# A change to a kernel

A Trainium2 kernel in Tile. Each change is traced through the code before it is run; then its result is given, and at the end why.

## The inputs

From the reference program:

~~~python
D_MODEL = 1024
BATCH = 1
SEQ = 2048
DEPTH = 1
DEC_BATCH = 1
DEC_SEQ = 256
PAST_LEN = 128
MIX_WIDTH = D_MODEL
MLA_HEADS = 8
QK_NOPE_DIM = 64
QK_ROPE_DIM = 32
V_HEAD_DIM = 64
Q_LORA_RANK = 256
KV_LORA_RANK = 128
KV_A_DIM = KV_LORA_RANK + QK_ROPE_DIM
QK_HEAD_DIM = QK_NOPE_DIM + QK_ROPE_DIM
MLA_WIDTH = MLA_HEADS * V_HEAD_DIM
ROPE_THETA = 10000.0
Q_BLOCK = 128
SSD_HEADS = 8
SSD_HEAD_DIM = 64
SSD_WIDTH = SSD_HEADS * SSD_HEAD_DIM
SSD_GROUPS = 2
HEADS_PER_GROUP = SSD_HEADS // SSD_GROUPS
D_STATE = 128
D_CONV = 5
CHUNK = 128
CONV_DIM = SSD_WIDTH + 2 * SSD_GROUPS * D_STATE
D_IN_PROJ = Q_LORA_RANK + KV_A_DIM + SSD_WIDTH + CONV_DIM + 2 * SSD_HEADS
IN_SPLITS = [Q_LORA_RANK,
             Q_LORA_RANK + KV_A_DIM,
             Q_LORA_RANK + KV_A_DIM + SSD_WIDTH,
             Q_LORA_RANK + KV_A_DIM + SSD_WIDTH + CONV_DIM]
D_FF = -(-8 * D_MODEL // (3 * 256)) * 256
EPS = 1e-6
kernel_name = 'hymba_mla_ssd_bidir_encoder'
~~~

The reference program's inputs, by name, type and shape:

~~~text
x_prompt: float32 [1, 2048, 1024]
x_sample: float32 [1, 256, 1024]
attn_norm_g: float32 [1, 1024]
w_in: float32 [1, 1024, 1968]
q_a_norm_g: float32 [1, 256]
w_q_b: float32 [1, 256, 768]
kv_a_norm_g: float32 [1, 128]
w_kv_b: float32 [1, 128, 1024]
conv_w: float32 [1, 5, 1024]
conv_b: float32 [1, 1024]
dt_bias: float32 [1, 2, 8]
a_log: float32 [1, 2, 8]
d_skip: float32 [1, 8]
ssd_norm_g: float32 [1, 512]
attn_out_norm_g: float32 [1, 512]
w_out: float32 [1, 1024, 1024]
ffn_norm_g: float32 [1, 1024]
w_gate: float32 [1, 1024, 2816]
w_up: float32 [1, 1024, 2816]
w_down: float32 [1, 2816, 1024]
final_norm_g: float32 [1024]
~~~

## The kernel

This version passes the check below. Parts that the changes do not touch are left out, as marked.

~~~python
import math
from collections import deque
from contextlib import ExitStack
import numpy as np
import concourse.bass as bass
import concourse.tile as tile
from concourse import mybir
from concourse._compat import with_exitstack
F32 = mybir.dt.float32
F32R = mybir.dt.float32r
I32 = mybir.dt.int32
AF = mybir.ActivationFunctionType
# ... lines 13 to 15 left out
DRAM = bass.MemoryType.DRAM
P = 128
D = 1024
KD = D // P
NH = 8
NOPE, ROPE, VD = 64, 32, 64
QKD = NOPE + ROPE
QL, KVL = 256, 128
SH, SP, NG, NST = 8, 64, 2, 128
SW = SH * SP
# ... lines 26 to 28 left out
NF = FF // P
# ... lines 30 to 35 left out
def hymba_kernel(ctx: ExitStack, tc: tile.TileContext, io, seqs, dbg=None):
    nc = tc.nc
    T = sum(x.shape[0] for x, _ in seqs)
    NT = T // P
    tile_src, tile_dst, tile_pos, seq_tiles = [], [], [], []
    for x, y in seqs:
        first = len(tile_src)
        n = x.shape[0] // P
        seq_tiles.append((first, n))
        for i in range(n):
            tile_src.append(x[i * P:(i + 1) * P, :])
            tile_dst.append(y[i * P:(i + 1) * P, :])
            tile_pos.append(i)
    def blocks(size):
        out = []
        for first, n in seq_tiles:
            for i in range(0, n, size):
                out.append((first + i, min(size, n - i)))
# ... lines 54 to 56 left out
    base = ctx.enter_context(tc.tile_pool(name="base", bufs=1))
    mixer = ExitStack()
    const = mixer.enter_context(tc.tile_pool(name="const", bufs=1))
    dram = ctx.enter_context(tc.tile_pool(name="dram", bufs=1, space=DRAM))
    later = []
    def cload(name, shape, src, pool=const, now=False):
        t = pool.tile(shape, F32, name=name)
        later.append(lambda: nc.sync.dma_start(t, src))
        if now:
            later.pop()()
        return t
    ident = cload("ident", [P, P], io["c_mats"][:, 0, :], base, True)
    g_attn = cload("g_attn", [P, KD], io["attn_norm_g"], now=True)
    cm = cload("cm", [P, 5, P], io["c_mats"][:, 1:, :])
    m_le, m_gt, m_ge, m_lt, m_one = (cm[:, i, :] for i in range(5))
    g_ffn = cload("g_ffn", [P, KD], io["ffn_norm_g"], base)
    g_q = cload("g_q", [P, 2], io["q_a_norm_g"])
    g_kv = cload("g_kv", [P, 1], io["kv_a_norm_g"])
    cw = cload("cw", [P, KD, NTAP], io["conv_w"])
    cb = cload("cb", [P, KD], io["conv_b"])
    rows = cload("rows", [P, 40], io["c_rows"].to_broadcast([P, 40]))
    dtb, alog, dskip = rows[:, 0:16], rows[:, 16:32], rows[:, 32:40]
    dtall = const.tile([P, NT, 16], F32, name="dtall")
# ... lines 80 to 86 stand in the diff
    d_off = dram.tile([4, 2 * NT, SH, P], F32, name="d_off")
    d_x2 = [dram.tile([P, D], F32, name=f"d_x2{i}") for i in range(NT)]
    def f(t):
        return t.bitcast(F32)
    def pool(stack, name, bufs, **kw):
        return stack.enter_context(tc.tile_pool(name=name, bufs=bufs, reuse_waits="tile", **kw))
    def mm3(ps, wh, wl, xh, xl, start, stop):
        nc.tensor.matmul(ps, wh, xh, start=start, stop=False)
        nc.tensor.matmul(ps, wh, xl, start=False, stop=False)
        nc.tensor.matmul(ps, wl, xh, start=False, stop=stop)
    def split_w(hi, lo, raw, eng="pool"):
        if eng == "pool":
            nc.gpsimd.tensor_scalar(hi, raw, 1.0, 0.0, op0=ALU.mult, op1=ALU.add)
        elif eng == "act":
            nc.scalar.activation(hi, raw, AF.Copy)
        else:
            nc.vector.tensor_copy(hi, raw)
        nc.vector.tensor_tensor(lo, raw, f(hi), op=ALU.subtract)
    def split_ps(hi, lo, ps, g=None):
        if g is None:
            nc.scalar.activation(hi, ps, AF.Copy)
            nc.vector.tensor_tensor(lo, ps, f(hi), op=ALU.subtract)
        else:
            nc.scalar.activation(hi, ps, AF.Copy, scale=g)
            nc.vector.scalar_tensor_tensor(lo, ps, g, f(hi), op0=ALU.mult, op1=ALU.subtract)
    def rsqrt(pool, ss, n, width, name):
        ms = pool.tile([P, n], F32, name="rs_ms", tag="rs_ms")
        y = pool.tile([P, n], F32, name="rs_y", tag="rs_y")
        u = pool.tile([P, n], F32, name="rs_u", tag="rs_u")
        nc.vector.tensor_scalar(ms, ss, 1.0 / width, EPS, op0=ALU.mult, op1=ALU.add)
        nc.vector.tensor_scalar(y.bitcast(I32), ms.bitcast(I32), -0.5, MAGIC, op0=ALU.mult, op1=ALU.add)
        for _ in range(3):
            nc.vector.scalar_tensor_tensor(u, y, -0.5, y, op0=ALU.mult, op1=ALU.mult)
            nc.vector.tensor_tensor(u, u, ms, op=ALU.mult)
            nc.vector.scalar_tensor_tensor(y, u, 1.5, y, op0=ALU.add, op1=ALU.mult)
        return y
    banks = pool(ctx, "banks", 1, space=PSUM)
    cycles = {"m": ["ma", "mb"], "t": ["ta", "ta", "tb"]}
    def bank(tag):
        if tag in cycles:
            cycles[tag].append(cycles[tag].pop(0))
            tag = cycles[tag][-1]
        return banks.tile([P, 512], F32, name=f"bank_{tag}", tag=tag, bufs={"ma": 2, "mb": 2, "ta": 2, "tb": 1, "o": 1}[tag])
    hpool = ExitStack()
    hp = pool(hpool, "h", 2, side="right")
    with ExitStack() as ph:
# ... lines 133 to 135 left out
        sb = pool(ph, "a_sb", 2)
# ... lines 137 to 141 left out
        def load_w(dst_hi, dst_lo, src, n):
            raw = sb.tile([P, 2, 512], F32, name="raw", tag="kq", bufs=5)
# ... lines 144 to 146 left out
        def x_rows(t0, nt, room=None):
            ss = sb.tile([P, nt], F32, name="ss", tag="ss")
# ... lines 149 to 168 left out
        def rope(src, nh, pos, name):
# ... lines 170 to 176 left out
            nc.gpsimd.tensor_tensor(a, v, cosb, op=ALU.mult)
            nc.gpsimd.tensor_tensor(b, v, sinb, op=ALU.mult)
            nc.gpsimd.tensor_tensor(v[:, :, 0, :], a[:, :, 0, :], b[:, :, 1, :], op=ALU.subtract)
            nc.gpsimd.tensor_tensor(v[:, :, 1, :], a[:, :, 1, :], b[:, :, 0, :], op=ALU.add)
        def latent(t0, i, hT, ssl):
            hT, c = hT[i // 2], slice(i % 2 * P, (i % 2 + 1) * P)
            ps = bank("m")
            for k in range(KD):
                mm3(ps[:, :WA], hT[:, 0, k, c], hT[:, 1, k, c], wa[:, 0, k, :], wa[:, 1, k, :], k == 0, k == KD - 1)
            lat = sb.tile([P, WA], F32, name="lat", tag="lat", bufs=4)
            nc.scalar.activation(lat, ps[:, :WA], AF.Copy)
            junk2 = sb.tile([P, QL], F32, name="junk2", tag="junk2", bufs=1)
            nc.scalar.activation(junk2, lat[:, :QL], AF.Square, accum_out=ssl[:, 0, i:i + 1])
            nc.scalar.activation(junk2[:, :KVL], lat[:, QL:QL + KVL], AF.Square, accum_out=ssl[:, 1, i:i + 1])
            nc.vector.tensor_copy(dtall[:, t0 + i, :], lat[:, QL + KVL + ROPE:])
            rope(lat[:, QL + KVL:QL + KVL + ROPE].rearrange("p (h r) -> p h r", h=1), 1, tile_pos[t0 + i], "k")
            return lat
        def gate(t0, i, hT):
            hT, c = hT[i // 2], slice(i % 2 * P, (i % 2 + 1) * P)
            ps = bank("m")
            for k in range(KD):
                mm3(ps, hT[:, 0, k, c], hT[:, 1, k, c], wz[:, 0, k, :], wz[:, 1, k, :], k == 0, k == KD - 1)
            z = sb.tile([P, SW], F32, name="z", tag="z")
            nc.scalar.activation(z, ps, AF.Silu)
            nc.sync.dma_start(d_z[t0 + i], z)
        def latent_turn(t0, nt, lats, ssl):
            n = nt * P
            rq = rsqrt(sb, ssl[:, 0, :], nt, QL, "q")
            rk = rsqrt(sb, ssl[:, 1, :], nt, KVL, "k")
            for i in range(nt):
                nc.vector.tensor_scalar(lats[i][:, :QL], lats[i][:, :QL], rq[:, i:i + 1], None, op0=ALU.mult)
                nc.vector.tensor_scalar(lats[i][:, QL:QL + KVL], lats[i][:, QL:QL + KVL], rk[:, i:i + 1], None, op0=ALU.mult)
            lT = sb.tile([P, 2, 3, 512], F32R, name="lT", tag="lT", bufs=1)
            for j in (2, 0, 1):
                ps = bank("t")
                for i in range(nt):
                    nc.tensor.transpose(ps[:, i * P:(i + 1) * P], lats[i][:, j * P:(j + 1) * P], ident)
                split_ps(lT[:, 0, j, :n], lT[:, 1, j, :n], ps[:, :n], g_q[:, j:j + 1] if j < 2 else g_kv[:, 0:1])
            ps = bank("t")
            for i in range(nt):
# ... lines 217 to 223 stand in the diff
            ps = bank("m")
            c = slice(p * P, (p + 1) * P)
            mm3(ps[:, :n], wk[:, 0, 0, c], wk[:, 1, 0, c], lT[:, 0, 2, :n], lT[:, 1, 2, :n], True, True)
            ks = sb.tile([P, 2, 512], F32R, name="kq", tag="kq", bufs=5)
            split_ps(ks[:, 0, :n], ks[:, 1, :n], ps[:, :n])
            nc.sync.dma_start(d_k[p][:, :, t0 * P:t0 * P + n], f(ks)[:, :, :n])
        def vals(t0, i, lT):
            c = slice(i * P, (i + 1) * P)
            ps = bank("m")
            mm3(ps, lT[:, 0, 2, c], lT[:, 1, 2, c], wk[:, 0, 1, :], wk[:, 1, 1, :], True, True)
# ... lines 234 to 237 left out
        def queries(t0, i, lT, qs):
            c = slice(i * P, (i + 1) * P)
            q = sb.tile([P, NH, QKD], F32, name="q", tag="q", bufs=4)
            for j in range(2):
                ps = bank("m")
                s = slice(j * 384, (j + 1) * 384)
                for k in range(2):
                    mm3(ps[:, :384], lT[:, 0, k, c], lT[:, 1, k, c], wq[:, 0, k, s], wq[:, 1, k, s], k == 0, k == 1)
                nc.scalar.activation(q[:, j * 4:(j + 1) * 4, :], ps[:, :384].rearrange("p (h d) -> p h d", h=4), AF.Copy, scale=SCALE)
            rope(q[:, :, NOPE:], NH, tile_pos[t0 + i], "q")
            qs[i] = q
        def query_turn(t0, nt, qs, h):
            n = nt * P
            ps = bank("t")
            for i in range(nt):
                nc.tensor.transpose(ps[:QKD, i * P:(i + 1) * P], qs[i][:, h, :], ident)
            qst = sb.tile([P, 2, 512], F32R, name="kq", tag="kq", bufs=5)[:QKD]
            split_ps(qst[:, 0, :n], qst[:, 1, :n], ps[:QKD, :n])
            nc.sync.dma_start(d_q[h][:, :, t0 * P:t0 * P + n], f(qst)[:, :, :n])
        def load_pair(w, src, n, k):
            load_w(w[:, 0, k:k + 2, :], w[:, 1, k:k + 2, :], src[:, k:k + 2, :], n)
        def load_rest():
            for k in range(0, KD, 2):
                load_pair(wz, io["w_z"], SW, k)
            load_w(wk[:, 0], wk[:, 1], io["w_kv"], 512)
            for j in range(2):
                s = slice(j * 384, (j + 1) * 384)
                load_w(wq[:, 0, :, s], wq[:, 1, :, s], io["w_q"][:, :, s], 384)
        bl = blocks(4)[::-1]
        with tc.manual_schedule(engines={mybir.EngineType.DVE}):
            room = sb.tile([P, 3, D], F32, name="room", tag="lT", bufs=1) if bl[0][1] < 4 else None
            xs, hT = x_rows(*bl[0], room), new_hT(bl[0][1])
            for k in range(0, KD, 2):
                load_pair(wa, io["w_a"], WA, k)
                x_turn(xs, bl[0][1], hT, k)
                x_turn(xs, bl[0][1], hT, k + 1)
        load_rest()
        for job in later:
            job()
        todo = deque()
        for b, (t0, nt) in enumerate(bl):
# ... lines 279 to 284 stand in the diff
            for i in range(nt):
                lats.append(latent(t0, i, hT, ssl))
                for _ in range(4 if i else 0):
                    if todo:
                        todo.popleft()()
            while todo:
                todo.popleft()()
            if nxt:
                for j, t in enumerate(hT):
                    nc.sync.dma_start(d_hT[t0 + 2 * j], f(t))
                xs = x_rows(*nxt)
            gates = deque(lambda i=i: gate(t0, i, hT) for i in range(nt))
            for i in range(nt // 2 if b else nt):
                gates.popleft()()
            lT = latent_turn(t0, nt, lats, ssl)
            qs = {}
            work = [lambda i=i: queries(t0, i, lT, qs) for i in range(nt)]
            work += [lambda p=p: keys(t0, nt, lT, p) for p in range(NH // 2)]
            work += [lambda i=i: vals(t0, i, lT) for i in range(nt)]
            if nxt:
                while gates:
                    gates.popleft()()
                hT = new_hT(nxt[1])
                turns = [lambda k=k: x_turn(xs, nxt[1], hT, k) for k in range(KD)]
            else:
                turns = []
                work[nt + 2:nt + 2] = gates
            for i, job in enumerate(work):
                job()
                if i < len(turns):
                    turns[i]()
            for job in turns[len(work):]:
                job()
            todo.extend(lambda h=h, t0=t0, nt=nt, qs=qs: query_turn(t0, nt, qs, h) for h in range(NH))
        while todo:
            todo.popleft()()
    dpool = pool(mixer, "decays", 1)
    dfs, dtd, dec, dts, coarse, fine, off = (dpool.tile([P, 2, NT, SH], F32, name=m) for m in ("dfs", "dtd", "dec", "dts", "coarse", "fine", "off"))
    dsplit = dpool.tile([P, 2, NT, SH], F32, name="dsplit")
    av = dpool.tile([P, 16], F32, name="av")
    with ExitStack() as ph:
        st = pool(ph, "b_st", 2)
        wps = [pool(ph, f"b_w{i}", 1) for i in range(3)]
        wx = [wps[(j + 4) // 5].tile([P, 2, KD, P], F32R, name=f"wx{j}") for j in range(KD)]
        def soften():
# ... lines 330 to 332 left out
            nc.vector.tensor_scalar(av, av, -1.0, None, op0=ALU.mult)
            u, e, s, s2, w = (t.rearrange("p d c h -> p (d c h)").rearrange("p (c h) -> p c h", h=16) for t in (dfs, dtd, dec, coarse, fine))
            nc.vector.tensor_tensor(u, dtall, bc(dtb), op=ALU.add)
            nc.vector.tensor_scalar(e, u, -1.0, None, op0=ALU.mult)
            nc.vector.tensor_tensor(e, e, u, op=ALU.min)
            nc.scalar.activation(e, e, AF.Exp)
            nc.vector.tensor_scalar(s, e, 2.0, None, op0=ALU.add)
            nc.vector.reciprocal(s, s)
            nc.vector.tensor_tensor(s, s, e, op=ALU.mult)
            nc.vector.tensor_tensor(s2, s, s, op=ALU.mult)
            nc.vector.tensor_scalar(w, s2, 2.0 / 17, None, op0=ALU.mult)
            for c in (15, 13, 11, 9, 7, 5, 3):
                nc.vector.scalar_tensor_tensor(w, w, 2.0 / c, s2, op0=ALU.add, op1=ALU.mult)
            nc.vector.scalar_tensor_tensor(w, w, 2.0, s, op0=ALU.add, op1=ALU.mult)
            nc.vector.scalar_tensor_tensor(u, u, 0.0, w, op0=ALU.max, op1=ALU.add)
            da = e
            nc.vector.tensor_tensor(da, u, bc(av), op=ALU.mult)
            for d in range(2):
                nc.vector.tensor_copy(dts[:, d], u[:, :, d * SH:(d + 1) * SH])
                nc.vector.tensor_copy(dsplit[:, d], da[:, :, d * SH:(d + 1) * SH])
            nc.vector.tensor_scalar(coarse, dsplit, GRID, None, op0=ALU.add)
            nc.vector.tensor_scalar(coarse, coarse, -GRID, None, op0=ALU.add)
            nc.vector.tensor_tensor(fine, dsplit, coarse, op=ALU.subtract)
# ... lines 356 to 361 stand in the diff
        bl = blocks(BT)
        n = BT * P
        starts = {a for a, _ in seq_tiles}
        X, Y, H = {}, {}, {}
        def load_h(b):
            t0, nt = bl[b]
            H[b] = hp.tile([P, 2, KD, n], F32R, name="hT", tag="hT")
            nc.sync.dma_start(f(H[b]), d_hT[t0])
        H.update(enumerate(hT))
        for j in range(KD):
            raw = st.tile([P, KD, P], F32, name="rawx", tag="rawx")
            nc.sync.dma_start(raw, io["w_x"][:, j])
            c = slice(j * P, (j + 1) * P)
# ... lines 375 to 381 stand in the diff
                for k in range(KD):
                    mm3(ps[:, jj, :], wx[j + jj][:, 0, k, :], wx[j + jj][:, 1, k, :], H[b][:, 0, k, :], H[b][:, 1, k, :], k == 0, k == KD - 1)
            nc.scalar.activation(X[b][:, j:j + 2, 2:n + 2], ps, AF.Copy)
        def last(b):
            return b + 1 == len(bl) or bl[b + 1][0] in starts
        def halo(b, j):
            c = slice(j, j + 2)
            if bl[b][0] in starts:
                nc.gpsimd.memset(X[b][:, c, 0:2], 0.0)
            else:
                nc.scalar.activation(X[b][:, c, 0:2], X[b - 1][:, c, n:n + 2], AF.Copy)
                nc.scalar.activation(X[b - 1][:, c, n + 2:n + 4], X[b][:, c, 2:4], AF.Copy)
            if last(b):
                nc.gpsimd.memset(X[b][:, c, n + 2:n + 4], 0.0)
        def conv(b, j):
            t0, nt = bl[b]
            if j == 0:
                Y[b] = sb.tile([P, KD, n], F32, name="Y", tag="Y")
            x, y = X[b], Y[b]
            for j in (j, j + 1):
                nc.scalar.activation(y[:, j, :], x[:, j, 0:n], AF.Identity, bias=cb[:, j:j + 1], scale=cw[:, j, 0:1])
                for t in range(1, NTAP):
                    nc.vector.scalar_tensor_tensor(y[:, j, :], x[:, j, t:t + n], cw[:, j, t:t + 1], y[:, j, :], op0=ALU.mult, op1=ALU.add)
            if j == KD - 1:
# ... lines 406 to 415 left out
        for d, m in enumerate((m_gt, m_lt)):
            nc.vector.tensor_scalar(never[:, d], m, -2.0 ** 100, None, op0=ALU.mult)
        for d in range(2):
            r = mp.tile([P, SH, P], F32R, name=f"rows{d}")
            o = mp.tile([P, P], F32R, name=f"offs{d}")
            raw = sb.tile([P, SH + 1, P], F32, name="rk", tag="Y")
# ... lines 422 to 425 left out
        def load_rows(c):
            for d in range(2):
                r, o = fix[d]
                for q in range(3):
                    at = (0, 8, 32)[q]
                    nc.sync.dma_start(f(r)[at:at + SH], d_cum[q, d * NT + c, :SH * SH * P].rearrange("(h x l) -> h x l", h=SH, l=P))
                for q in range(4):
                    at = (16, 24, 40, 48)[q]
# ... lines 434 to 490 left out
        def scan(c, y, w, xs, bt, yo, xd):
# ... lines 492 to 496 left out
            old = state["s"]
            if old is not None:
                po = bank("tb")
# ... lines 500 to 502 left out
                to = mp.tile([P, SH, SP], F32, name="to", tag="to")
                nc.vector.tensor_tensor(to, po.rearrange("p (h d) -> p h d", h=SH), hb(dfs, 0, c), op=ALU.mult)
                nc.gpsimd.tensor_tensor(yo, yo, to, op=ALU.add)
            for d in range(2):
                po = bank("tb")
# ... lines 508 to 510 left out
                ns = sb.tile([P, SW], F32, name=f"ns{d}", tag=f"ns{d}")
# ... lines 512 to 541 left out
        for b in range(nb + 2):
            parts = {}
            if 0 <= b - 2 < nb:
                t0, nt = bl[b - 2]
                ys = [Y[b - 2][:, :, i * P:(i + 1) * P] for i in range(nt)]
            else:
                nt, ys = 0, []
# ... lines 549 to 574 left out
    mla = {}
    for t0, nt in blocks(4):
        t = mpool.tile([P, nt, SW], F32, name=f"mla{t0}")
        mla.update({t0 + i: t[:, i:i + 1, :] for i in range(nt)})
        mla[t0, nt] = t
    HF = NF // 2
    d_B = {m: dram.tile([P, HF, 512], F32, name=f"d_B{m}") for m in (4, 5, 6, 7)}
    def block_sums():
        for j in range(HF):
            top, low = (op.tile([P, D], F32, name="o", tag="o") for _ in range(2))
            nc.sync.dma_start(top, io["w_down"][j])
            nc.sync.dma_start(low, io["w_down"][j + HF])
            yield
            b11, b12, b21, b22 = top[:, :512], top[:, 512:], low[:, :512], low[:, 512:]
            for m, out, x, y in ((5, b11, b12, b11), (7, b12, b22, b12), (6, b22, b22, b11), (4, b21, b21, b22)):
                nc.gpsimd.tensor_tensor(out, x, y, op=ALU.subtract)
                yield
                nc.sync.dma_start(d_B[m][:, j], out)
    G = 3
    W = G * P
    assert NT % (2 * G) == 0
    order = [c for c, _ in falling(1)]
    parts = [(order[i:i + G], order[i + G:i + 2 * G]) for i in range(0, NT, 2 * G)]
    kv0 = pool(mixer, "c_kv0", 1)
    small = pool(mixer, "d_s", 2)
    w0p = pool(mixer, "d_w0", 1)
    ends = {a + m - 1 for a, m in seq_tiles}
    bst, wo, mix = {}, {}, {}
    def load_wo(k, home):
        wo[k] = home.tile([P, 2, D], F32R, name=f"wo{k}")
        raw = op.tile([P, D], F32, name="o", tag="o")
        nc.sync.dma_start(raw, io["w_out"][:, k, :])
        split_w(wo[k][:, 0], wo[k][:, 1], raw, "pool" if k % 2 else "act")
    def mix_tiles():
        a = kv0.tile([P, 9, SW], F32, name="mixk", tag="k")
        b = kv0.tile([P, NT * P], F32, name="mixv", tag="v")
        mix["y"], mix["z"], mix["sc"] = ([a[:, i, :] for i in r] for r in ((0, 1, 2), (3, 4), (5, 6)))
        mix["g"] = a[:, 7], a[:, 8]
        mix["nsb"], mix["to"] = ([b[:, i * SW:(i + 1) * SW] for i in r] for r in ((0, 1), (2,)))
        mix["ct"] = [b[:, 3 * SW + i * NG * P:3 * SW + (i + 1) * NG * P] for i in range(2)]
        nc.sync.dma_start(mix["g"][0], io["mix_g"][:, :SW].to_broadcast([P, SW]))
        nc.sync.dma_start(mix["g"][1], io["mix_g"][:, SW:].to_broadcast([P, SW]))
    def nxt(name):
        mix[name].append(mix[name].pop(0))
        return mix[name][-1]
    def hbd(a, c):
# ... lines 621 to 666 stand in the diff
                held.append(turn.popleft()())
                if not hold:
                    release()
            while len(prod) > LAG or (prod and not more):
                prod.popleft()()
                if not more:
# ... lines 673 to 685 stand in the diff
            nc.sync.dma_start(f(v), d_v[:, h, :].rearrange("(t p) d -> p t d", p=P))
            return k, v
        def block(h, k, v, t0, nt, s0, sn):
            n = nt * P
# ... lines 690 to 704 stand in the diff
                mm3(ps[:, :m * P], q[:, 0, c], q[:, 1, c], k[:, 0, kk], k[:, 1, kk], True, True)
                nc.vector.tensor_reduce(mx[:, j:j + 1], ps[:, :m * P], axis=AX.X, op=ALU.max, negate=nch == 1)
                return ps
# ... lines 708 to 720 stand in the diff
                    if j == min(1, nch - 1):
                        release()
                        while tail:
                            tail.popleft()()
                    if 2 <= j < nch - 1 or j == 2 == nch - 1:
                        step()
                if nch == 1:
                    step()
                    weight(i, 0, pss[0], mx[:, 0:1])
                    step()
                    continue
                nc.vector.tensor_reduce(mx[:, nch:nch + 1], mx[:, :nch], axis=AX.X, op=ALU.max, negate=True)
                bias = mx[:, nch:nch + 1]
                for j in range(nch - 1):
                    if j < 2:
                        step()
                    weight(i, j, pss[j], bias)
                tail.append(lambda i=i, ps=pss[-1], bias=bias: weight(i, nch - 1, ps, bias))
                step(hold=True)
            po = [None]
            def turned(kt):
# ... lines 742 to 747 stand in the diff
            def product(kt, pT):
                if kt == 0:
                    po[0] = bank("o")
                nc.tensor.matmul(po[0][:, :n], v[:, s0 + kt, :], pT[:, 0, :n], start=kt == 0, stop=False)
                nc.tensor.matmul(po[0][:, :n], v[:, s0 + kt, :], pT[:, 1, :n], start=False, stop=kt == sn - 1)
                if kt == sn - 1:
                    finish()
            def finish():
                ot = lp.tile([P, 512], F32, name="ot", tag="ot")
                nc.scalar.activation(ot[:, :n], po[0][:, :n], AF.Copy)
                late.append((count[0] + 2, lambda: turned_back(ot)))
            def turned_back(ot):
                ri = sb.tile([P, 4, 1], F32, name="ri", tag="ri")
                if nch > 1:
                    nc.vector.tensor_reduce(ri[:, :nt], rs[:, :nt], axis=AX.X, op=ALU.add)
                    nc.vector.reciprocal(ri[:, :nt], ri[:, :nt])
                else:
                    nc.vector.reciprocal(ri[:, :nt], rs[:, :nt])
                ps = bank("t").rearrange("p (i t d) -> p i t d", i=4, t=2)
                for i in range(nt):
                    nc.tensor.transpose(ps[:, i], ot[:, i * P:(i + 1) * P], ident)
                lo = sb.tile([P, 4, VD], F32, name="lo", tag="lo", bufs=1)
                nc.scalar.activation(lo[:, :nt], ps[:, :nt, 1, :], AF.Copy)
                nc.vector.tensor_tensor(lo[:, :nt], ps[:, :nt, 0, :], lo[:, :nt], op=ALU.add)
                nc.gpsimd.tensor_tensor(mla[t0, nt][:, :, h * VD:(h + 1) * VD], lo[:, :nt], ri[:, :nt].to_broadcast([P, nt, VD]), op=ALU.mult)
            for kt in range(sn):
                turn.append(lambda kt=kt: turned(kt))
        work = [(h, s0 + o, min(4, sn - o), s0, sn) for h in range(NH) for s0, sn in seq_tiles for o in list(range(0, sn, 4))[::-1 if h == NH - 1 else 1]]
        heads = {}
        def next_block():
            h, *rest = work.pop(0)
            if h not in heads:
                heads[h] = load_head(h)
            block(h, *heads[h], *rest)
# ... lines 782 to 803 stand in the diff
                step()
    hbs = [pool(ctx, "e_hb0", 1, side="right")]
    H, first_xs = {}, {}
    def columns_of(s, half, xs):
        h = hbs[half].tile([P, KD, W], F32, name=f"hB{half}", tag="hB")
        for k in range(KD):
            ps = bank(("tb", "o")[k % 2])
            for i in range(G):
                nc.tensor.transpose(ps[:, i * P:(i + 1) * P], xs[i][:, k * P:(k + 1) * P], ident)
            nc.scalar.activation(h[:, k, :], ps[:, :W], AF.Copy, scale=g_ffn[:, k:k + 1])
# ... lines 814 to 820 stand in the diff
            for part, src in enumerate((mla[c][:, 0, :], y)):
                ps = bank("t").rearrange("p (k n) -> p k n", k=4)
                for k in range(4):
                    nc.tensor.transpose(ps[:, k, :], src[:, k * P:(k + 1) * P], ident)
                split_ps(mT[:, 0, part * 4:part * 4 + 4, :], mT[:, 1, part * 4:part * 4 + 4, :], ps)
            return mT
        def project(c, mT):
            xt = mp.tile([P, D], F32, name="xr", tag="xr")
            nc.sync.dma_start(xt, tile_src[c])
            for half in range(2):
                s = slice(half * 512, (half + 1) * 512)
                ps = bank("m")
                for k in range(KD):
                    mm3(ps, mT[:, 0, k, :], mT[:, 1, k, :], wo[k][:, 0, s], wo[k][:, 1, s], k == 0, k == KD - 1)
                nc.vector.tensor_tensor(xt[:, s], ps, xt[:, s], op=ALU.add)
            nc.sync.dma_start(d_x2[c], xt)
            if c in order[:2 * G]:
                xn = op.tile([P, D], F32, name="o", tag="o")
                ss = sb.tile([P, 1], F32, name="ss5", tag="ss5")
                nc.scalar.activation(xn, xt, AF.Square, accum_out=ss)
                r = rsqrt(sb, ss, 1, D, "g")
                nc.vector.tensor_scalar(xn, xt, r, None, op0=ALU.mult)
                first_xs[c] = xn
            if c == order[G]:
# ... lines 845 to 851 stand in the diff
            if 0 <= i - 2 < NT:
                mTs[i - 2] = turned(order[i - 2], ys.pop(i - 2))
            if 0 <= i - 3 < NT:
                project(order[i - 3], mTs.pop(i - 3))
    mixer.close()
    HK = KD // 2
    hbs.append(pool(ctx, "e_hb1", 1, side="right"))
    MS = (1, 2, 6, 5, 3, 7, 4)
    d_A = {(m, s): dram.tile([P, HF, G, P], F32, name=f"d_A{m}_{s}") for m in MS for s in range(len(parts))}
    with ExitStack() as ph:
        rp = pool(ph, "e_raw", 3)
        u1 = pool(ph, "e_u1", 1)
        wp = pool(ph, "e_w", 8)
        up = pool(ph, "e_u", 1)
        tp = pool(ph, "e_t", 2)
        gp = pool(ph, "e_g", 1)
        sb = pool(ph, "e_sb", 2)
        def normed(tiles):
            xs = []
            for c in tiles:
                if c in first_xs:
                    xs.append(first_xs.pop(c))
                    continue
                xt = op.tile([P, D], F32, name="o", tag="o")
                nc.sync.dma_start(xt, d_x2[c])
                ss = sb.tile([P, 3], F32, name="ss3", tag="ss3")
                for half in range(2):
                    junk = tp.tile([P, 512], F32, name="junk4", tag="S1")
                    nc.scalar.activation(junk, xt[:, half * 512:(half + 1) * 512], AF.Square, accum_out=ss[:, half:half + 1])
                nc.vector.tensor_tensor(ss[:, 2:3], ss[:, 0:1], ss[:, 1:2], op=ALU.add)
                r = rsqrt(sb, ss[:, 2:3], 1, D, "f")
                nc.vector.tensor_scalar(xt, xt, r[:, 0:1], None, op0=ALU.mult)
                xs.append(xt)
# ... lines 885 to 887 left out
        def split(dst, src):
            nc.scalar.activation(dst[:, 0], src, AF.Copy)
            nc.vector.tensor_tensor(dst[:, 1], src, f(dst)[:, 0], op=ALU.subtract)
# ... lines 891 to 915 left out
        def weights(s, j, m, u):
            if m == 1:
                raw = rp.tile([P, 2, KD, P], F32, name="rawf", tag="rawf")
                nc.sync.dma_start(raw, io["w_gu"][u, :, j::HF])
                raws[u] = raw, None
            raw, s1 = raws[u]
# ... lines 922 to 950 left out
        X, Z, V, C = {}, {}, {}, {}
        def new(name, bufs=1):
            return gp.tile([P, W], F32, name=name, tag=name, bufs=bufs)
        def taken(name, u, ps):
# ... lines 955 to 1013 left out
        for i, (s, j, m, u) in enumerate(groups):
# ... lines 1015 to 1017 left out
            if s + 1 < len(parts) and u:
                if m == 1 and j in (4, 7):
                    turned(s + 1, (j - 4) // 3)
                if j == HF - 1 and m in (1, 2, 5, 3, 7, 4):
# ... lines 1022 to 1024 left out
    with ExitStack() as ph:
        rp = pool(ph, "f_raw", 4)
        ap = pool(ph, "f_a", 2)
        pool(ph, "f_pad", 1).tile([P, 16], F32, name="pad")
        wp = pool(ph, "f_w", 16)
        cp = pool(ph, "f_c", 1)
        gp = pool(ph, "f_g", 1)
        sb = pool(ph, "f_sb", 2)
        gf = gp.tile([P, D], F32, name="gf")
        nc.sync.dma_start(gf, io["final_norm_g"].to_broadcast([P, D]))
        acc = {}
        B = {1: (0, 0), 2: (1, 0), 3: (1, 1)}
        def columns(m, j):
            raw = rp.tile([P, 512], F32, name="rawd", tag="rawd")
            if m in B:
                i, half = B[m]
                nc.sync.dma_start(raw, io["w_down"][j + i * HF, :, half * 512:(half + 1) * 512])
            else:
                nc.sync.dma_start(raw, d_B[m][:, j])
            w = wp.tile([P, 2, 512], F32R, name="wd", tag="wd")
            nc.scalar.activation(w[:, 0], raw, AF.Copy)
            nc.vector.tensor_tensor(w[:, 1], raw, f(w)[:, 0], op=ALU.subtract)
            return w
        n_a = [0]
        def operand(m, s, t):
# ... lines 1050 to 1059 stand in the diff
            nc.scalar.activation(junk, y, AF.Square, accum_out=sst)
            r = rsqrt(sb, sst, 1, D, "o")
            nc.vector.scalar_tensor_tensor(y, y, r, gf, op0=ALU.mult, op1=ALU.mult)
            nc.sync.dma_start(tile_dst[c], y)
        def add(out, ps, x):
            nc.vector.tensor_tensor(out, ps, x, op=ALU.add)
        L, R = slice(0, 512), slice(512, 1024)
        AHEAD = 5
        work = [(m, s, t) for m in (1, 6, 5, 7, 3, 4, 2) for s in range(len(parts)) for t in range(G)]
        n_m = len(parts) * G
        cols = {m: [] for m, _, _ in work}
        def prepare(m, upto):
# ... lines 1072 to 1089 stand in the diff
            y0, y1 = acc[lo[t]], acc[hi[t]]
            if m == 1:
                nc.scalar.activation(y0[:, L], ps, AF.Copy)
            elif m == 6:
                add(y1[:, L], ps, y0[:, L])
            elif m == 5:
                add(y0[:, R], ps, y1[:, L])
            elif m == 7:
                add(y1[:, R], ps, y0[:, R])
                add(y1[:, L], ps, y1[:, L])
            elif m == 3:
                add(y0[:, R], ps, y0[:, R])
                for c in (hi[t], lo[t]):
                    xt = op.tile([P, D], F32, name="o", tag="o")
                    nc.sync.dma_start(xt, d_x2[c])
                    nc.vector.tensor_tensor(acc[c], acc[c], xt, op=ALU.add)
            elif m == 4:
                add(y1[:, L], ps, y1[:, L])
                finish(hi[t], y1)
            else:
                add(y0[:, L], ps, y0[:, L])
                finish(lo[t], y0)
def layout(inputs):
# ... lines 1113 to 1119 left out
    cuts = np.cumsum([0, QL, KVL + ROPE, SW, CONVD, 2 * SH])
    out["w_a"] = kp(np.concatenate([w[:, :cuts[2]], w[:, cuts[4]:]], axis=1))
    out["w_z"] = kp(w[:, cuts[2]:cuts[3]])
    out["w_x"] = kp(w[:, cuts[3]:cuts[4]]).reshape(P, KD, KD, P).transpose(0, 2, 1, 3)
# ... lines 1124 to 1126 left out
    out["w_out"] = kp(a["w_out"][0])
    gu = np.stack([a["w_gate"][0], a["w_up"][0]])
    out["w_gu"] = gu.reshape(2, KD, P, NF, P).transpose(0, 2, 3, 1, 4)
    out["w_down"] = a["w_down"][0].reshape(NF, P, D)
    def cols(g):
# ... lines 1132 to 1148 left out
    for q, at in enumerate((16, 24, 40, 48)):
# ... lines 1150 to 1168 left out
~~~

## The check

Each version is built for the chip and then run in the instruction-level simulator with its race detector on. The run must end, and the outputs must be finite and agree with the reference within bounds. A version can fail by a data race, a semaphore race, a deadlock, NaN or inf, wrong values, a read of memory that it has not written, or a refusal by the build. The simulator fills memory that was never written with NaN and refuses most reads of bytes that still belong to an earlier tile. Tile gives a tile its slot at its first write; tiles of one tag take their slots in the order in which the code first writes them, while other ready work may be reordered; a deadlock over slots is found when the kernel is built.

## Change 1, to the kernel above

~~~diff
--- before.py
+++ after.py
@@ -80,7 +80,7 @@
     d_hT = {t0: dram.tile([P, 2, KD, nt * P], F32, name=f"d_hT{t0}") for t0, nt in blocks(2)}
     d_q = [dram.tile([QKD, 2, T], F32, name=f"d_q{h}") for h in range(NH)]
     d_k = [dram.tile([P, 2, T], F32, name=f"d_k{p}") for p in range(NH // 2)]
-    d_kr = dram.tile([ROPE, 2, T], F32, name="d_kr")
+    d_kr = dram.tile([2 * ROPE, 2, T], F32, name="d_kr")
     d_v = dram.tile([T, NH, P], F32, name="d_v")
     d_z, d_y, d_C, d_sb = ([dram.tile([P, SW if m != "C" else NG * P], F32, name=f"d_{m}{i}") for i in range(NT)] for m in ("z", "y", "C", "sb"))
     d_cum = dram.tile([3, 2 * NT, SH * (SH + 1) * P], F32, name="d_cum")
@@ -217,7 +217,7 @@
                 nc.tensor.transpose(ps[:ROPE, i * P:(i + 1) * P], lats[i][:, QL + KVL:QL + KVL + ROPE], ident)
             krs = sb.tile([P, 2, 512], F32R, name="kq", tag="kq", bufs=5)[:ROPE]
             split_ps(krs[:, 0, :n], krs[:, 1, :n], ps[:ROPE, :n])
-            nc.sync.dma_start(d_kr[:, :, t0 * P:t0 * P + n], f(krs)[:, :, :n])
+            nc.sync.dma_start(d_kr[:ROPE, :, t0 * P:t0 * P + n], f(krs)[:, :, :n])
             return lT
         def keys(t0, nt, lT, p):
             n = nt * P
@@ -279,6 +279,7 @@
             n = nt * P
             if b == 2:
                 nc.sync.dma_start(d_cum.rearrange("q g x -> (q g) x"), io["c_zero"])
+                nc.sync.dma_start(d_kr[ROPE:].rearrange("r t n -> r (t n)"), io["c_zero"][:ROPE, :2 * T])
             nxt = bl[b + 1] if b + 1 < len(bl) else None
             ssl = sb.tile([P, 2, nt], F32, name="ssl", tag="ssl")
             lats = []
@@ -356,6 +357,7 @@
             nc.vector.tensor_scalar(off, dts, 1e-37, None, op0=ALU.max)
             nc.scalar.activation(off, off, AF.Ln)
         soften()
+        xp = pool(ph, "b_x", 3)
         mp = pool(ph, "b_m", 1)
         sb = pool(ph, "b_sb", 2)
         BT = 2
@@ -375,7 +377,7 @@
             split_w(wx[j][:, 0], wx[j][:, 1], raw, "pool" if j % 2 else "act")
         def proj(b, j):
             if j == 0:
-                X[b] = sb.tile([P, KD, n + 4], F32, name="X", tag="X", bufs=3)
+                X[b] = xp.tile([P, KD, n + 4], F32, name="X", tag="X")
             ps = bank("ma").rearrange("p (j n) -> p j n", j=2)
             for jj in range(2):
                 c = slice((j + jj) * P, (j + jj + 1) * P)
@@ -621,46 +623,72 @@
         return a[:, 1, c, :].rearrange("p (h o) -> p h o", o=1).to_broadcast([P, SH, SP])
     def by_head(a):
         return a.rearrange("p (h d) -> p h d", h=SH)
-    def ssd_out(c):
+    def ssd_loads(c):
         y, z, sc = nxt("y"), nxt("z"), nxt("sc")
         nc.sync.dma_start(y, d_y[c])
         nc.sync.dma_start(z, d_z[c])
         nc.sync.dma_start(sc, d_sb[c])
+        ct = None
         if c not in ends:
             ct = nxt("ct")
             nc.sync.dma_start(ct, d_C[c])
-            old = bst["s"]
-            ns = nxt("nsb")
-            nc.gpsimd.tensor_tensor(by_head(ns), by_head(old), hbd(dec, c), op=ALU.mult)
-            nc.vector.tensor_tensor(ns, ns, sc, op=ALU.add)
-            bst["s"] = ns
-            po = bank("t")
+        return y, z, sc, ct
+    def ssd_steps(c, y, z, sc, ct, done):
+        hold = {}
+        def scanned():
+            hold["old"], hold["ns"] = bst["s"], nxt("nsb")
+            nc.gpsimd.tensor_tensor(by_head(hold["ns"]), by_head(hold["old"]), hbd(dec, c), op=ALU.mult)
+            hold["po"] = bank("t")
             for g in range(NG):
                 s = slice(g * 256, (g + 1) * 256)
-                nc.tensor.matmul(po[:, s], ct[:, g * P:(g + 1) * P], old[:, s], start=True, stop=True)
-            to = nxt("to")
-            nc.vector.tensor_tensor(by_head(to), by_head(po), hbd(dfs, c), op=ALU.mult)
-            nc.gpsimd.tensor_tensor(y, y, to, op=ALU.add)
-        else:
-            bst["s"] = sc
-        nc.vector.tensor_tensor(y, y, z, op=ALU.mult)
-        ss = small.tile([P, 16], F32, name="ss2", tag="ss2")
-        nc.scalar.activation(z, y, AF.Square, accum_out=ss[:, 1:2])
-        return y, z, ss
+                nc.tensor.matmul(hold["po"][:, s], ct[:, g * P:(g + 1) * P], hold["old"][:, s], start=True, stop=True)
+            hold["to"] = nxt("to")
+            nc.vector.tensor_tensor(by_head(hold["to"]), by_head(hold["po"]), hbd(dfs, c), op=ALU.mult)
+        def added():
+            nc.vector.tensor_tensor(hold["ns"], hold["ns"], sc, op=ALU.add)
+            bst["s"] = hold["ns"]
+        def summed():
+            nc.gpsimd.tensor_tensor(y, y, hold["to"], op=ALU.add)
+        def gated():
+            if c in ends:
+                bst["s"] = sc
+            nc.vector.tensor_tensor(y, y, z, op=ALU.mult)
+        def squared():
+            ss = small.tile([P, 16], F32, name="ss2", tag="ss2", bufs=3)
+            nc.scalar.activation(z, y, AF.Square, accum_out=ss[:, 1:2])
+            done(y, z, ss)
+        return ([] if c in ends else [scanned, added, summed]) + [gated, squared]
+    def ssd_out(c):
+        out = []
+        for job in ssd_steps(c, *ssd_loads(c), lambda *a: out.extend(a)):
+            job()
+        return out
+    def gather_steps(c, y, z, ss):
+        hold = {}
+        def squared():
+            nc.scalar.activation(z, mla[c][:, 0, :], AF.Square, accum_out=ss[:, 0:1])
+        def rooted():
+            hold["r"] = rsqrt(small, ss[:, :2], 2, SW, "m")
+        def mixed():
+            nc.vector.scalar_tensor_tensor(mla[c][:, 0, :], mla[c][:, 0, :], hold["r"][:, 0:1], mix["g"][0], op0=ALU.mult, op1=ALU.mult)
+        def scaled():
+            nc.vector.scalar_tensor_tensor(y, y, hold["r"][:, 1:2], mix["g"][1], op0=ALU.mult, op1=ALU.mult)
+        return [squared, rooted, mixed, scaled]
     def gather(c, y, z, ss):
-        nc.scalar.activation(z, mla[c][:, 0, :], AF.Square, accum_out=ss[:, 0:1])
-        r = rsqrt(small, ss[:, :2], 2, SW, "m")
-        nc.vector.scalar_tensor_tensor(mla[c][:, 0, :], mla[c][:, 0, :], r[:, 0:1], mix["g"][0], op0=ALU.mult, op1=ALU.mult)
-        nc.vector.scalar_tensor_tensor(y, y, r[:, 1:2], mix["g"][1], op0=ALU.mult, op1=ALU.mult)
+        for job in gather_steps(c, y, z, ss):
+            job()
         return y
     with ExitStack() as ph:
         kvs = [kv0]
         qp = pool(ph, "c_q", 2)
+        pr0, pr1 = pool(ph, "c_p0", 1), pool(ph, "c_p1", 1)
+        free = deque((pr0 if i < 12 else pr1, f"pr{i}") for i in range(20))
         lp = pool(ph, "c_l", 2)
         sb = pool(ph, "c_sb", 2)
         kvs.append(pool(ph, "c_kv1", 1))
         turn, prod, late, held, tail, count = deque(), deque(), deque(), deque(), deque(), [0]
         LAG = 4
+        jobs = deque()
         def step(hold=False):
             more = bool(turn)
             if turn:
@@ -673,13 +701,15 @@
                     break
             if late and late[0][0] <= count[0]:
                 late.popleft()[1]()
+            if jobs and count[0] % 2:
+                jobs.popleft()()
             count[0] += 1
         def release():
             while held:
                 held.popleft()()
         def load_head(h):
             kv = kvs[h % 2]
-            k = kv.tile([QKD, 2, T], F32R, name="k", tag="k")
+            k = kv.tile([P, 2, T], F32R, name="k", tag="k")
             nc.sync.dma_start(f(k)[:NOPE], d_k[h // 2][(h % 2) * NOPE:(h % 2 + 1) * NOPE])
             nc.sync.dma_start(f(k)[NOPE:], d_kr)
             v = kv.tile([P, NT, P], F32R, name="v", tag="v")
@@ -690,15 +720,16 @@
             first = count[0] == 0
             chunks = [(a, min(4, sn - a)) for a in range(0, sn, 4)]
             nch = len(chunks)
-            q = qp.tile([QKD, 2, 512], F32R, name="q", tag="q")
-            nc.sync.dma_start(f(q)[:, :, :n], d_q[h][:, :, t0 * P:t0 * P + n])
-            rs = sb.tile([P, 4, nch], F32, name="rs", tag="rs", bufs=4)
-            pr = {}
+            q = qp.tile([P, 2, 512], F32R, name="q", tag="q")
+            nc.sync.dma_start(f(q)[:QKD, :, :n], d_q[h][:, :, t0 * P:t0 * P + n])
+            nc.sync.dma_start(f(q)[QKD:, :, :n], d_q[h][:P - QKD, :, t0 * P:t0 * P + n])
+            rs = qp.tile([P, 4, 4], F32, name="rs", tag="rs", bufs=4)[:, :, :nch]
+            pr, taken = {}, {}
             def score(i, j, mx):
                 a, m = chunks[j]
                 c = slice(i * P, (i + 1) * P)
-                if first and i % 2 and j < 3:
-                    ps = bank("t")
+                if first and i < 3:
+                    ps = bank(("ma", "ma", "ta", "ta")[j])
                 else:
                     ps = bank("m")
                 kk = slice((s0 + a) * P, (s0 + a + m) * P)
@@ -708,13 +739,15 @@
             def weight(i, j, ps, bias):
                 m = chunks[j][1]
                 if sn > 2:
-                    e = sb.tile([P, 512], F32, name="pr", tag="pr", bufs=20)
+                    at = free.popleft()
+                    e = at[0].tile([P, 512], F32, name="pr", tag=at[1])
+                    taken.setdefault(j, []).append(at)
                 else:
                     e = sb.tile([P, 256], F32, name="pr1", tag="pr1", bufs=2)
                 nc.scalar.activation(e[:, :m * P], ps[:, :m * P], AF.Exp, bias=bias, accum_out=rs[:, i, j:j + 1])
                 pr[i, j] = e
             for i in range(nt):
-                mx = sb.tile([P, 5], F32, name="mx", tag="mx", bufs=4)
+                mx = qp.tile([P, 16], F32, name="mx", tag="mx", bufs=4)
                 pss = []
                 for j in range(nch):
                     pss.append(score(i, j, mx))
@@ -742,6 +775,8 @@
                 ps = bank("t")
                 for i in range(nt):
                     nc.tensor.transpose(ps[:, i * P:(i + 1) * P], pr[i, kt // 4][:, kt % 4 * P:(kt % 4 + 1) * P], ident)
+                if kt % 4 == 3:
+                    free.extend(taken.pop(kt // 4, ()))
                 pT = lp.tile([P, 2, 512], F32R, name="pT", tag="pT", bufs=6)
                 prod.append(lambda: product(kt, pT))
                 return lambda: split_ps(pT[:, 0, :n], pT[:, 1, :n], ps[:, :n])
@@ -782,22 +817,38 @@
         next_block()
         sums = block_sums()
         with tc.manual_schedule(engines={mybir.EngineType.PE, mybir.EngineType.Activation, mybir.EngineType.DVE, mybir.EngineType.Pool}):
-            ys = {}
+            ys, third = {}, []
             while work:
                 next_block()
                 for _ in range(2):
                     next(sums, None)
-                if len(work) == 3:
+                if len(work) == 4:
                     for _ in sums:
                         pass
                     mix_tiles()
-                    load_wo(0, w0p)
-                if len(work) < 3:
-                    ys[2 - len(work)] = ssd_out(order[2 - len(work)])
-                if len(work) == 1:
-                    ys[0] = gather(order[0], *ys[0])
-            for i in (1, 2):
-                ys[i] = gather(order[i], *ys[i])
+                    wo[0] = w0p.tile([P, 2, D], F32R, name="wo0")
+                    raw = op.tile([P, D], F32, name="o", tag="o")
+                    nc.sync.dma_start(raw, io["w_out"][:, 0, :])
+                    jobs.extend([
+                        lambda: nc.scalar.activation(wo[0][:, 0], raw, AF.Copy),
+                        lambda: nc.vector.tensor_tensor(wo[0][:, 1], raw, f(wo[0])[:, 0], op=ALU.subtract)])
+                    loads = [ssd_loads(c) for c in order[:2]]
+                    for i in range(2):
+                        jobs.extend(ssd_steps(order[i], *loads[i], lambda *a, i=i: ys.update({i: a})))
+                    jobs.append(lambda: third.append(ssd_loads(order[2])))
+                if len(work) == 3:
+                    while jobs:
+                        jobs.popleft()()
+                    jobs.extend(ssd_steps(order[2], *third[0], lambda *a: ys.update({2: a})))
+                if len(work) == 2:
+                    while jobs:
+                        jobs.popleft()()
+                    steps = [gather_steps(order[i], *ys[i]) for i in range(3)]
+                    jobs.extend([t[0] for t in steps] + [job for t in steps for job in t[1:]])
+            while jobs:
+                jobs.popleft()()
+            for i in range(3):
+                ys[i] = ys[i][0]
             while tail:
                 tail.popleft()()
             while turn or prod or late:
@@ -814,7 +865,7 @@
         H[s, half] = h
     with ExitStack() as ph:
         sb = pool(ph, "d_sb", 2)
-        wp = pool(ph, "d_w", 1)
+        wps = [pool(ph, f"d_w{k}", 1) for k in range(1, KD)]
         mp = pool(ph, "d_m", 2)
         def turned(c, y):
             mT = mp.tile([P, 2, KD, P], F32R, name="mT", tag="mT", bufs=3)
@@ -845,7 +896,7 @@
                 columns_of(0, 0, [first_xs.pop(t) for t in order[:G]])
         mTs = {}
         for k in range(1, KD):
-            load_wo(k, wp)
+            load_wo(k, wps[k - 1])
         for i in range(2, NT + 3):
             if 2 < i < NT:
                 ys[i] = gather(order[i], *ssd_out(order[i]))
@@ -1050,10 +1101,19 @@
             raw = ap.tile([P, HF, P], F32, name="rawa", tag="rawa")
             nc.sync.dma_start(raw, d_A[m, s][:, :, t])
             n_a[0] += 1
+            if n_a[0] == 3:
+                out = []
+                for j in range(0, HF, 4):
+                    jn = min(4, HF - j)
+                    a = op.tile([P, 2, 4, P], F32R, name="a3", tag="o")
+                    nc.scalar.activation(a[:, 0, :jn], raw[:, j:j + jn], AF.Copy)
+                    nc.vector.tensor_tensor(a[:, 1, :jn], raw[:, j:j + jn], f(a)[:, 0, :jn], op=ALU.subtract)
+                    out += [(a[:, 0, i, :], a[:, 1, i, :]) for i in range(jn)]
+                return out
             a = hbs[n_a[0] % 2].tile([P, 2, HF, P], F32R, name="as", tag="hB")
             nc.scalar.activation(a[:, 0], raw, AF.Copy)
             nc.vector.tensor_tensor(a[:, 1], raw, f(a)[:, 0], op=ALU.subtract)
-            return a
+            return [(a[:, 0, j, :], a[:, 1, j, :]) for j in range(HF)]
         def finish(c, y):
             junk = gp.tile([P, D], F32, name="junk5", tag="junk5")
             sst = sb.tile([P, 1], F32, name="sst", tag="sst")
@@ -1072,18 +1132,18 @@
             while len(cols[m]) < upto:
                 cols[m].append(columns(m, len(cols[m])))
         prepare(1, AHEAD)
-        ahead = operand(*work[0])
+        ahead = deque(operand(*w) for w in work[:3])
         for i, (m, s, t) in enumerate(work):
             lo, hi = parts[s]
             prepare(m, HF)
-            a = ahead
-            if i + 1 < len(work):
-                ahead = operand(*work[i + 1])
+            a = ahead.popleft()
+            if i + 1 < len(work) and not ahead:
+                ahead.append(operand(*work[i + 1]))
             if i % n_m == n_m - 2 and i + 2 < len(work):
                 prepare(work[i + 2][0], AHEAD)
             ps = bank("m")
             for j in range(HF):
-                mm3(ps, a[:, 0, j, :], a[:, 1, j, :], cols[m][j][:, 0], cols[m][j][:, 1], j == 0, j == HF - 1)
+                mm3(ps, *a[j], cols[m][j][:, 0], cols[m][j][:, 1], j == 0, j == HF - 1)
             if m == 1:
                 for c in (lo[t], hi[t]):
                     acc[c] = cp.tile([P, D], F32, name=f"acc{c}", tag=f"acc{c}")
~~~

### Trace

1. Hunks in order.
- `d_kr` grows to [64, 2, T]; the key-rope store goes to rows `:ROPE`.
- At `b == 2` rows `ROPE:` are filled from `io["c_zero"]`.
- X moves to its own pool `b_x`, 3 buffers.
- `ssd_out` and `gather` are cut into step lists; `ss2` gets 3 buffers.
- `free` hands out 20 tags `pr0`..`pr19` over pools `c_p0` and `c_p1`.
- `jobs` runs inside `step`.
- k and q become 128 partitions; `rs` and `mx` move to `qp`.
- First-block scores use banks ma, ma, ta, ta for `i < 3`.
- `turned` returns tags.
- The tail loop starts the mixer work at `len(work) == 4`.
- `wo[1..7]` get one pool each.
- `operand` returns a list; the third operand lives in `op` under tag "o"; `ahead` is a deque.

2. New bytes of k and q. `NT % 6 == 0`, and lengths 2048 and 256 give NT = 18, T = 2304. `f(k)[NOPE:]` is 64 rows and `d_kr` has 64, so shapes match. Rows 32..63 of `d_kr` need a writer: `d_kr[ROPE:].rearrange(...)` is [32, 4608]. `c_zero` already fills `d_cum` viewed as [108, 9216] with no broadcast, so the slice `[:ROPE, :2 * T]` lies inside it. `blocks(4)` has 4 + 1 = 5 entries, so `b == 2` occurs. Both the hi and lo planes become zero. q rows 96..127 come from `d_q[h][:P - QKD]`, 32 rows of finite stored data. The extra contraction terms are finite times zero. Scores keep their values, with no NaN. The contents of `c_zero` are in left-out lines; its name and use as the fill of `d_cum` support zeros.

3. Does `free.popleft()` ever meet an empty deque? A long block has nt = 4, nch = 4 and takes 16 tags. Per `i` there are four steps: one at j = 2, two before weights 0 and 1, one with hold. The first block takes 15 and leaves its last weight in `tail`. Second block, i = 0: the tail takes the 16th (4 free); weights 0..2 take 3 (1 free); the fourth step is kt = 3 and returns chunk 0's four tags (5 free). i = 1: tail, three weights, 1 free; kt = 7 returns four. The same holds for i = 2 and i = 3. The low mark is 1. After a short block four turns have already run, so more is free. `taken[3]` has its fourth entry before kt = 15, because the tail runs at j = 1 of the next block, or at j = 0 if that is a short block.

4. Reuse of a tag: the transposes reading the old tile are traced before `free.extend`, so the new ACT write follows every reader in code. On PE those transposes precede the scores of later rows, and nothing there waits on the later weight. No cycle.

5. First-block banks. i = 0 fills both ma and both ta. score(1,0) waits on weight(0,0), score(1,1) on weight(0,1), score(1,2) on weight(0,2), all traced earlier. score(1,3) waits on weight(0,3), which the tail issues at j = 1. Row 3 uses `bank("m")`, alternating ma and mb; weights 0 and 1 of row 2 precede it. This closes.

6. `rs` sliced to nch columns: `accum_out=rs[:, i, j:j+1]` writes exactly what the later reduce over `rs[:, :nt]` reads. `mx` uses columns 0..4. Space grows by a few hundred bytes; the total cannot be formed. `ss2` adds one 64-byte slot.

7. Mixer tiles one block earlier: is head 6 finished with `kv0`? 40 blocks exist; at `len(work) == 4` head 7 has had its first block, in `kvs[1]`. After head 6's short block 12 + 2 = 14 turns remain. The 16 steps of head 7's first block take 14; the two empty steps pop one product each, and LAG 4 falls to 2. So two products reading head 6's v are still untraced when `mix_tiles` creates `mixv`, and `ssd_loads(order[1])` may load `ct` into it. This is a real suspicion.

8. Follow it. That DMA is on SP, which is not among the `manual_schedule` engines. Its tile gets the slot only once v is released, after v's last reader. Those products run at steps 3 and 4 of the next block. They depend on q and scores, not on the mix tiles. The first PE instruction that needs `ct` is `scanned` of order[1]: jobs 0..3 are two wo jobs, `gated`, `squared`; it is job 4, on the fifth odd count, near step 9 or 10. PE order is thus products, then scanned matmul. A cycle would need the `ct` load placed on SP ahead of the next q load; with the slot unavailable, ready q loads can go first. No deadlock is shown. k of head 6 is last read by its scores, already traced.

9. PSUM inside jobs: `scanned` takes a t bank and DVE evacuates it in the same job. With one held split there are at most three t tiles in the ta, ta, tb rotation, and `release()` at j = 1 comes before the next step. No wait on a later instruction.

10. State order in jobs. order[0] is in `ends` (otherwise `bst["s"]` would be missing); `gated` sets `bst["s"] = sc`. order[1] reads it in `scanned`. `ssd_loads(order[2])` is queued last, so reuse of order[0]'s sc and z buffers comes after their readers. z in gather is only a junk output. `third[0]` is read after the drain at `len(work) == 3`; ys 0..2 exist after the drain at 2.

11. Is mla complete when gather jobs run? `falling` is not printed; the earlier code gathered these three before draining the short block and the offset-0 block, and head 7 runs offsets reversed, so tiles 15, 14, 13 fit. Their block's last products come at step 4 of head 7's third block, and `turned_back` two counts later, before `len(work) == 2`. All heads are present before `mixed` scales.

12. Closures: `raw` in the wo lambdas is not rebound before jobs 0 and 1 run; `i=i` binds the ys key. `ys[i][0]` is y, as `turned` expects.

13. Final phase. NF = 22, HF = 11; chunks 4, 4, 3 give 11 pairs. `a3` is 2·4·128·4 = 4096 bytes, equal to an `op` tile; three live ones fit, since `normed` keeps three. Counts 1, 2, 3 use hbs[1], hbs[0], `op`. At i = 2 the deque empties and operand 4 takes hbs[0], last read at i = 1; at i = 3 operand 5 takes hbs[1], read at i = 0. `*a[j]` supplies wh, wl.

14. `b_x` and the `wps` pools keep the same sizes; `wps` is rebound only after the scan phase.

15. Weighing: nothing certain was found. The riskiest new access is the `ct` load into `mixv` while two head-6 products are pending; the rule that a tile gets its slot at its first write, with SP outside `manual_schedule`, closes it. If it fails, a deadlock over slots is the likeliest form. The forecast is a pass.

Verdict before the run: it passes the check (chance of passing: 82 in 100).

### Result

The version passed the check. It also gave the right result on a Trainium2 chip.

## Why change 1 passed

A near version deadlocked:

~~~text
DeadlockException: Deadlock detected!
Tile o_17692 (needed by I-17693, InstDMACopy from kernel.py::608) is waiting for a slot of tag 'o' (without tag= or offset=, a tile's tag is its name) of pool 'e_o' (bufs=4); all of that tag's slots are held by o_17672, o_17677, o_17682, o_17687.
Tile rs_y_17296 (needed by I-17299, InstTensorScalarPtr from kernel.py::117) is waiting for a slot of tag 'rs_y' (without tag= or offset=, a tile's tag is its name) of pool 'd_s' (bufs=2); all of that tag's slots are held by rs_y_17198, rs_y_17258.
[cut]
~~~

From that version to this one:

~~~diff
--- before.py
+++ after.py
@@ -844,5 +844,6 @@
                     while jobs:
                         jobs.popleft()()
-                    jobs.extend(job for t in zip(*(gather_steps(order[i], *ys[i]) for i in range(3))) for job in t)
+                    steps = [gather_steps(order[i], *ys[i]) for i in range(3)]
+                    jobs.extend([t[0] for t in steps] + [job for t in steps for job in t[1:]])
             while jobs:
                 jobs.popleft()()
~~~

The easiest place to break is the split of `gather` into steps for three chunks at once. `rooted` takes a `rs_y` tile from `small`, and the message gives that tag in `d_s` two slots. The last readers of that tile are `mixed` and `scaled`, two later jobs.

In the near version the `zip` queued all three `squared`, then all three `rooted`, then the rest. The third `rs_y` (`rs_y_17296`) waited on `rs_y_17198` and `rs_y_17258`, the first two roots: in the printed code only `rooted` takes `rs_y` from `small`. Their readers came after the third rsqrt on DVE, which `tc.manual_schedule` keeps in written order. That is the cycle.

Here `[t[0] for t in steps] + [job for t in steps for job in t[1:]]` hoists only `squared`, which takes no `small` tile. Each `rooted` is followed by its own `mixed` and `scaled`, so a root's readers always precede the next request. Three `ss` tiles do stay live together, and `bufs=3` on `ss2` covers them.

The waiting `o` tile is likely a consequence of the stopped DVE queue; the message does not show the link. The deciding rule, written order on the listed engines against slots freed by later readers, comes from the code and the message. The near version deadlocked at build, so nothing of it reached a chip.

The trace in hindsight. The forecast was right. 

The deciding check is missing, though. Steps 10 and 11 follow `ys`, buffer reuse and `mla` into the gather jobs, and step 6 counts `ss2`, but none counts live `rs_y` tiles against the two slots of `d_s`. Step 15 names the `ct` load into `mixv` as the riskiest access; the near run broke elsewhere.

The pass settles that steps 3 and 8 hide no build deadlock. Step 11's tile order rests on the left-out `falling`; step 2's zeros rest on the left-out contents of `c_zero`.

To carry over. When a routine that takes a pool tile is cut into steps and interleaved for several items on a manually ordered engine, count how many of its tiles are live before the first one's last reader, and compare with the tag's `bufs`.
